# A change to a kernel

A Trainium2 kernel in Tile. Each change is traced through the code before it is run; then its result is given, and at the end why.

## The inputs

From the reference program:

~~~python
D_MODEL = 1024
BATCH = 1
SEQ = 256
DEPTH = 2
D_MIX = D_MODEL
D_RG = D_MIX // 2
RG_BLOCKS = 8
RG_BLOCK_W = D_RG // RG_BLOCKS
CONV_W = 4
RG_C = 8.0
GLA_HEADS = 4
GLA_VD = D_MIX - D_RG
GLA_KD = GLA_VD // 2
GLA_DK = GLA_KD // GLA_HEADS
GLA_DV = GLA_VD // GLA_HEADS
GLA_RANK = 16
GLA_TAU = 16.0
GLA_CHUNK = 64
D_IN = 2 * D_RG + 2 * GLA_KD + 2 * GLA_VD + GLA_RANK
D_FF = 2816
N_EXPERTS = 8
TOP_K = 2
N_DENSE = (DEPTH + 1) // 2
N_MOE = DEPTH // 2
EPS = 1e-6
kernel_name = "hybrid_rglru_gla_moe_adaln_trunk"
_drawn_inputs = setup_inputs
def setup_inputs(seed: int = 0) -> dict:
    key = jax.random.key(seed)
    ks = jax.random.split(key, 32)
    def nrm(k, shape, scale):
        return scale * jax.random.normal(k, shape, jnp.float32)
    a0 = jax.random.uniform(ks[13], (DEPTH, D_RG), jnp.float32, 0.9, 0.999)
    a_root = a0 ** (1.0 / RG_C)
    rg_lambda = jnp.log(a_root) - jnp.log1p(-a_root)
    return {
        "x": nrm(ks[0], (BATCH, SEQ, D_MODEL), 1.0),
        "c": nrm(ks[1], (BATCH, D_MODEL), 1.0),
        "ada_w": nrm(ks[2], (DEPTH, D_MODEL, 6 * D_MODEL), 0.5 * D_MODEL ** -0.5),
        "ada_b": nrm(ks[3], (DEPTH, 6 * D_MODEL), 0.01),
        "norm_mix_g": 1.0 + nrm(ks[4], (DEPTH, D_MODEL), 0.05),
        "norm_ffn_g": 1.0 + nrm(ks[5], (DEPTH, D_MODEL), 0.05),
        "w_in": nrm(ks[6], (DEPTH, D_MODEL, D_IN), D_MODEL ** -0.5),
        "rg_conv_w": nrm(ks[7], (DEPTH, CONV_W, D_RG), CONV_W ** -0.5),
        "rg_conv_b": nrm(ks[8], (DEPTH, D_RG), 0.01),
        "rg_wa": nrm(ks[9], (DEPTH, RG_BLOCKS, RG_BLOCK_W, RG_BLOCK_W), RG_BLOCK_W ** -0.5),
        "rg_ba": nrm(ks[10], (DEPTH, D_RG), 0.01),
        "rg_wx": nrm(ks[11], (DEPTH, RG_BLOCKS, RG_BLOCK_W, RG_BLOCK_W), RG_BLOCK_W ** -0.5),
        "rg_bx": nrm(ks[12], (DEPTH, D_RG), 0.01),
        "rg_lambda": rg_lambda,
        "gla_wg2": nrm(ks[14], (DEPTH, GLA_RANK, GLA_KD), GLA_RANK ** -0.5),
        "gla_bg": nrm(ks[15], (DEPTH, GLA_KD), 0.1),
        "gla_norm_g": 1.0 + nrm(ks[16], (DEPTH, GLA_DV), 0.05),
        "w_out": nrm(ks[17], (DEPTH, D_MIX, D_MODEL), D_MIX ** -0.5),
        "ffn_w1": nrm(ks[18], (N_DENSE, D_MODEL, D_FF), D_MODEL ** -0.5),
        "ffn_w3": nrm(ks[19], (N_DENSE, D_MODEL, D_FF), D_MODEL ** -0.5),
        "ffn_w2": nrm(ks[20], (N_DENSE, D_FF, D_MODEL), D_FF ** -0.5),
        "router_w": nrm(ks[21], (N_MOE, D_MODEL, N_EXPERTS), D_MODEL ** -0.5),
        "moe_w1": nrm(ks[22], (N_MOE, N_EXPERTS, D_MODEL, D_FF), D_MODEL ** -0.5),
        "moe_w3": nrm(ks[23], (N_MOE, N_EXPERTS, D_MODEL, D_FF), D_MODEL ** -0.5),
        "moe_w2": nrm(ks[24], (N_MOE, N_EXPERTS, D_FF, D_MODEL), D_FF ** -0.5),
        "final_g": 1.0 + nrm(ks[25], (D_MODEL,), 0.05),
    }
def setup_inputs(seed=0):
    import zlib
    import numpy as np
    out = dict(_drawn_inputs(seed))
    spreads = {}
    factors = {'rg_conv_b': 4.403, 'rg_ba': 64.0, 'rg_bx': 44.518, 'gla_bg': 3.915, 'gla_norm_g': 3.926}
    for name, (base, spread) in spreads.items():
        noise = np.random.default_rng([zlib.crc32(name.encode()), seed]).standard_normal(out[name].shape)
        drawn = base * np.exp(spread * noise) if base else spread * noise
        out[name] = __import__('jax').numpy.asarray(drawn.astype(out[name].dtype))
    for name, factor in factors.items():
        out[name] = (out[name] * factor).astype(out[name].dtype)
    return out
~~~

## The kernel

This version passes the check below. Parts that the changes do not touch are left out, as marked.

~~~python
from contextlib import ExitStack
import concourse.bass as bass
import concourse.tile as tile
from concourse import mybir
from concourse._compat import with_exitstack
from concourse.masks import make_identity
F32 = mybir.dt.float32
F32R = mybir.dt.float32r
BF16 = mybir.dt.bfloat16
I32 = mybir.dt.int32
AF = mybir.ActivationFunctionType
ALU = mybir.AluOpType
AX = mybir.AxisListType
PSUM = bass.MemoryType.PSUM
P = 128
SEQ, D, DEPTH = 256, 1024, 2
NT = SEQ // P
KD = D // P
DFF = 2816
KF = DFF // P
NE = 8
EPS = 1e-6
TAU = 16.0
RAW_BUFS = 6
SPLIT_BUFS = 5
HOLD = 5
_COLS = {}
def _plan_cols():
    off = 0
    for name, n in (
        ("nmg", 16), ("nfg", 16), ("cT", 8), ("convw", 32), ("convb", 8), ("ba", 8),
        ("bx", 8), ("lam", 8), ("bg", 4), ("glag", 2), ("rw", 64),
    ):
        _COLS[name] = (off, n)
        off += n
    return off
NCOLS = _plan_cols()
@with_exitstack
# ... lines 39 to 59 left out
):
    nc = tc.nc
    pe, dve, act, pool = nc.tensor, nc.vector, nc.scalar, nc.gpsimd
    cst = ctx.enter_context(tc.tile_pool(name="cst", bufs=1))
    wk = ctx.enter_context(tc.tile_pool(name="wk", bufs=2))
    rawp = ctx.enter_context(tc.tile_pool(name="rawp", bufs=RAW_BUFS))
    splp = ctx.enter_context(tc.tile_pool(name="splp", bufs=SPLIT_BUFS))
    front = ctx.enter_context(ExitStack())
    pre = front.enter_context(tc.tile_pool(name="pre", bufs=1))
    psa = ctx.enter_context(tc.tile_pool(name="psa", bufs=4, space=PSUM))
    psb = ctx.enter_context(tc.tile_pool(name="psb", bufs=2, space=PSUM))
    psm = ctx.enter_context(tc.tile_pool(name="psm", bufs=2, space=PSUM))
    uid = [0]
    def nm(s):
        uid[0] += 1
        return f"{s}{uid[0]}"
    def pa():
        return psa.tile([P, 512], F32, tag="a", name=nm("pa"))
    def pb():
        return psb.tile([P, 512], F32, tag="b", name=nm("pb"))
    def pm():
        return psm.tile([P, 512], F32, tag="m", name=nm("pm"))
    def const(shape, dt, name, pl=cst):
        return pl.tile(shape, dt, tag=name, name=name)
    def load(ap):
        t = rawp.tile([P, 2048], F32, tag="raw", name=nm("raw"))
        nc.sync.dma_start(t[:], ap)
        return t
    def split(src, n=1024):
        hi = splp.tile([P, 1024], F32R, tag="whi", name=nm("whi"))
        lo = splp.tile([P, 1024], F32R, tag="wlo", name=nm("wlo"))
        with ExitStack() as order:
            if held["n"] > 0:
                held["n"] -= 1
                for i in held["behind"]:
                    order.enter_context(tc.issue_after(i.ins))
            act.activation(hi[:, :n], src, AF.Copy)
            dve.tensor_tensor(lo[:, :n], src, hi[:, :n].bitcast(F32), op=ALU.subtract)
        return hi, lo
    held = {"n": 0, "behind": []}
    def hold(n, *behind):
        held.update(n=n, behind=list(behind))
    def mm3(ps, l_hi, l_lo, r_hi, r_lo, first, last):
        pe.matmul(ps, l_hi, r_hi, start=first, stop=False)
        pe.matmul(ps, l_hi, r_lo, start=False, stop=False)
        pe.matmul(ps, l_lo, r_hi, start=False, stop=last)
    cv = const([P, NCOLS], F32, "cv")
    act.dma_start(cv[:], cols)
    xs = const([P, NT, D], F32, "xs")
    def col(name, i, n=1):
        o = _COLS[name][0] + i
        return cv[:, o:o + n]
    ident = const([P, P], F32, "ident")
# ... lines 113 to 129 left out
    act.activation(e_[:], lam, AF.Abs)
    act.activation(e_[:], e_[:], AF.Exp, scale=-1.0)
    dve.tensor_scalar(s_[:], e_[:], 2.0, None, op0=ALU.add)
    dve.reciprocal(s_[:], s_[:])
# ... lines 134 to 145 left out
    pool.memset(ones[:], 1.0)
    keep = const([P, SEQ], F32, "keep", pre)
    pool.memset(keep[:], 1.0)
    pool.memset(keep[:].rearrange("p (c i) -> p c i", i=64)[:, :, 0:1], 0.0)
# ... lines 150 to 156 left out
    def transpose(o, i):
        pe.transpose(o, i, ident[:i.shape[0], :i.shape[0]])
    gate_m = const([P, D], F32, "gate_m", pre)
    gate_f = const([P, D], F32, "gate_f")
    mod = {}
    def ada_group(layer, g, on_dve=False):
        bias = pre.tile([P, 512], F32, tag="abias", name=nm("abias"), bufs=2)
        for j in range(4):
            o = g * 2048 + j * 512
            act.dma_start(bias[32 * j:32 * j + 32, :],
                          ada_b[layer:layer + 1, o:o + 512].to_broadcast([32, 512]))
        if on_dve:
            acc = cst.tile([P, 2048], F32, tag="xn", name=nm("aacc"))
        else:
            ps = pb()
        for k in range(KD):
            w = load(ada_w[layer, k * P:(k + 1) * P, g * 2048:(g + 1) * 2048])
            if on_dve:
                if k == 0:
                    dve.tensor_scalar(acc[:], w[:], cs[:, 0:1], None, op0=ALU.mult)
                else:
                    dve.scalar_tensor_tensor(acc[:], w[:], cs[:, k:k + 1], acc[:], op0=ALU.mult, op1=ALU.add)
            else:
                for j in range(4):
                    pe.matmul(ps[32 * j:32 * j + 32, :], cact[:, k, :], w[:, j * 512:(j + 1) * 512],
                              start=(k == 0), stop=(k == KD - 1))
            if k < KD - 1:
                yield
        if on_dve:
            ps = pm()
            for j in range(4):
                pe.matmul(ps[32 * j:32 * j + 32, :], ones[:, 0:32], acc[:, j * 512:(j + 1) * 512],
                          start=True, stop=True)
        row = wk.tile([P, 512], F32, tag="arow", name=nm("arow"))
        dve.tensor_tensor(row[:], ps[:], bias[:], op=ALU.add)
        kinds = (("sh_m", "sc_m"), ("gt_m", "sh_f"), ("sc_f", "gt_f"))[g]
        if any(kd[:2] != "gt" for kd in kinds):
            tp = pm()
            tv = tp[:].rearrange("p (b j) -> p b j", b=4)
            for b in range(4):
                transpose(tv[:, b, :], row[:, b * P:(b + 1) * P])
            for v, kd in enumerate(kinds):
                if kd[:2] == "gt":
                    continue
                m = cst.tile([P, KD], F32, tag=f"{kd}{layer}", name=f"{kd}{layer}")
                for jj in range(2):
                    c0 = 32 * (2 * v + jj)
                    dve.tensor_copy(m[:, 4 * jj:4 * jj + 4].unsqueeze(2), tv[:, :, c0:c0 + 1])
                if kd[:2] == "sc":
                    gn = col("nmg" if kd == "sc_m" else "nfg", 8 * layer, 8)
                    dve.scalar_tensor_tensor(m[:], m[:], 1.0, gn, op0=ALU.add, op1=ALU.mult)
                mod[kd, layer] = m
        for v, kd in enumerate(kinds):
            if kd[:2] == "gt":
                rows[kd, layer] = (row, 64 * v)
        yield
    rows = {}
    def spread(kind, layer, use):
        row, c0 = rows[kind, layer]
        for jj in range(2):
            bp = pm()
            pe.matmul(bp[:], ident[:, c0 + 32 * jj:c0 + 32 * jj + 1].to_broadcast([P, P]), row[:],
                      start=True, stop=True)
            use(slice(jj * 512, (jj + 1) * 512), bp[:])
    def gate(kind, layer, dst):
        spread(kind, layer, lambda s, v: act.activation(dst[:, s], v, AF.Copy))
    queue = []
    def fill(n):
        while n > 0 and queue:
            if next(queue[0], "end") == "end":
                queue.pop(0)
            else:
                n -= 1
    def rest():
        fill(1000)
    def rms(t):
        ss = wk.tile([P, 2], F32, tag=f"ss{t}", name=nm("ss"))
        for c in range(2):
            s = slice(c * 512, (c + 1) * 512)
            junk = wk.tile([P, 512], F32, tag="s", name=nm("junk"))
            sq = act.activation(junk[:], xs[:, t, s], AF.Square, accum_out=ss[:, c:c + 1])
        rs = wk.tile([P, 1], F32, tag=f"rs{t}", name=nm("rs"))
        dve.tensor_scalar(rs[:], ss[:, 0:1], ss[:, 1:2], D * EPS, op0=ALU.add, op1=ALU.add)
        pool.tensor_tensor(rs[:], rs[:], mhalf[:, 0:1], op=ALU.pow)
        return rs, sq
    def norm():
        dg = []
        for t in range(NT):
            rs, sq = rms(t)
            dg.append(pre.tile([P, P], F32, tag=f"dg{t}", name=nm("dg")))
            dd = dve.tensor_scalar(dg[t][:], ident[:], rs[:], 32.0, op0=ALU.mult, op1=ALU.mult)
        hold(HOLD, sq, dd)
        return dg
    def modulated(dg, a, b, use):
        for k in range(0, KD, 2):
            tp = pm()
            tv = tp[:].rearrange("p (k t) -> p k t", k=2)
            for kk in range(2):
                for t in range(NT):
                    pe.matmul(tv[:, kk, t * P:(t + 1) * P], xs[:, t, (k + kk) * P:(k + kk + 1) * P], dg[t][:],
                              start=True, stop=True)
            h = pre.tile([P, 2, SEQ], F32, tag="h32", name=nm("h32"), bufs=2)
            for kk in range(2):
                act.activation(h[:, kk, :], tv[:, kk, :], AF.Identity,
                               bias=b[:, k + kk:k + kk + 1], scale=a[:, k + kk:k + kk + 1])
            use(k, h)
    def hi_lo_into(hi, lo):
        def use(k, h):
            dve.tensor_copy(hi[:, k:k + 2, :], h[:])
            dve.tensor_tensor(lo[:, k:k + 2, :], h[:], hi[:, k:k + 2, :].bitcast(F32), op=ALU.subtract)
        return use
    def wide(tag):
        return cst.tile([P, KD, SEQ], F32R, tag=tag, name=nm(tag))
    def load_fill(ap, n):
        t = load(ap)
        fill(n)
        return t
    def stationary_pair(ps, unit, h_hi, h_lo):
        parts = [split(unit[:, 0:1024]), split(unit[:, 1024:2048])]
        pv = ps.rearrange("p (b t) -> p b t", b=2)
        for b in range(2):
            for k in range(KD):
                hi, lo = parts[k // 4]
                o = (k % 4) * 256 + b * P
                wh, wl = hi[:, o:o + P], lo[:, o:o + P]
                pe.matmul(pv[:, b, :], wh, h_hi[:, k, :], start=(k == 0), stop=False)
                pe.matmul(pv[:, b, :], wh, h_lo[:, k, :], start=False, stop=False)
                pe.matmul(pv[:, b, :], wl, h_hi[:, k, :], start=False, stop=(k == KD - 1))
        return pv
    def residual(units, l_hi, l_lo, gate, n_fill=0):
        acc = [[pb(), pb()], [pa(), pa()]]
        n = 2 * len(units)
        def add(k0, parts, t, c):
            for i, (hi, lo) in enumerate(parts):
                k = k0 + i
                mm3(acc[t][c][:], l_hi[:, k, t * P:(t + 1) * P], l_lo[:, k, t * P:(t + 1) * P],
                    hi[:, c * 512:(c + 1) * 512], lo[:, c * 512:(c + 1) * 512], k == 0, k == n - 1)
        def parts_of(u):
            w = load(units[u])
            if u % 2 == 0:
                fill(n_fill)
            return [split(w[:, i * 1024:(i + 1) * 1024]) for i in range(2)]
        for u in range(len(units) - 2):
            for i, p in enumerate(parts_of(u)):
                for t in range(NT):
                    for c in range(2):
                        add(2 * u + i, [p], t, c)
        parts = parts_of(len(units) - 2) + parts_of(len(units) - 1)
        for t in range(NT):
            for c in range(2):
                add(n - 4, parts, t, c)
                s = slice(c * 512, (c + 1) * 512)
                y = pre.tile([P, 512], F32, tag="y", name=nm("y"), bufs=2)
                dve.tensor_tensor(y[:], acc[t][c][:], gate[:, s], op=ALU.mult)
                dve.tensor_tensor(xs[:, t, s], xs[:, t, s], y[:], op=ALU.add)
    def mixer(layer, per_unit, before_out):
        dg = norm()
        h_hi, h_lo = wide("wide_hi"), wide("wide_lo")
        modulated(dg, mod["sc_m", layer], mod["sh_m", layer], hi_lo_into(h_hi, h_lo))
        with tc.tile_pool(name=f"mix{layer}", bufs=1) as mp:
            def mt(shape, name, dt=F32):
                return mp.tile(shape, dt, tag=name, name=f"{name}{layer}")
            bda, bdx = mt([P, 4, P], "bda"), mt([P, 4, P], "bdx")
            for bd, w in ((bda, wa), (bdx, wx)):
                pool.memset(bd[:], 0.0)
                for p in range(2):
                    act.dma_start(bd[64 * p:64 * p + 64, :, 64 * p:64 * p + 64],
                                  w[layer, p::2].rearrange("g d e -> d g e"))
            wg = mt([16, 256], "wg")
            act.dma_start(wg[:], wg2[layer])
            fw = mt([P, P], "fl")
            act.dma_start(fw[:], winf[layer])
            fp = mt([P, 2, P], "gg", F32R)
            fhi, flo = fp[:, 0, :], fp[:, 1, :]
            act.activation(fhi, fw[:], AF.Copy)
            dve.tensor_tensor(flo, fw[:], fhi.bitcast(F32), op=ALU.subtract)
            ps = pa()
            for k in range(KD):
                mm3(ps[:16, :SEQ], fhi[:, 16 * k:16 * k + 16], flo[:, 16 * k:16 * k + 16],
                    h_hi[:, k, :], h_lo[:, k, :], k == 0, k == KD - 1)
            fl = mt([16, SEQ], "fl")
            act.activation(fl[:], ps[:16, :SEQ], AF.Copy)
            ps = pa()
            pv = ps[:].rearrange("p (b t) -> p b t", b=2)
            for b in range(2):
                pe.matmul(pv[:, b, :], wg[:, b * P:(b + 1) * P], fl[:], start=True, stop=True)
            ya, lf, cum = mt([P, 2, SEQ], "ya"), mt([P, 2, SEQ], "lf"), mt([P, 2, SEQ], "cum")
            for b in range(2):
                bgc = col("bg", 2 * layer + b)
                act.activation(ya[:, b, :], pv[:, b, :], AF.Abs, bias=bgc)
                dve.tensor_scalar(lf[:, b, :], pv[:, b, :], bgc, 0.0, op0=ALU.add, op1=ALU.min)
            act.activation(ya[:], ya[:], AF.Exp, scale=-1.0)
            act.activation(ya[:], ya[:], AF.Ln, bias=one[:])
            dve.tensor_tensor(lf[:], lf[:], ya[:], op=ALU.subtract)
            for b in range(2):
                dve.tensor_tensor_scan(cum[:, b, :], keep[:], lf[:, b, :], 0.0, op0=ALU.mult, op1=ALU.add)
            def chunks(t):
                return t[:].rearrange("p b (c i) -> p (b c) i", i=64)
            e1, e2, e3, e4 = (mt([P, 2, SEQ], f"e{i}") for i in range(4))
            cc = chunks(cum)
            dve.tensor_tensor(chunks(ya), cc, cc[:, :, 31:32].to_broadcast([P, 8, 64]), op=ALU.subtract)
            dve.tensor_tensor(chunks(lf), cc, cc[:, :, 63:64].to_broadcast([P, 8, 64]), op=ALU.subtract)
            act.activation(e1[:], ya[:], AF.Exp, scale=1.0 / TAU)
# ... lines 360 to 430 left out
            for g in range(4):
                dve.tensor_tensor_scan(i_[:, g, :], r_[:, g, :], u[:, g, :], 0.0, op0=ALU.mult, op1=ALU.add)
            def natural(u0, dst, func):
                ps = [pa(), pa()]
                for i in range(2):
# ... lines 436 to 447 left out
            vg = cst.tile([P, NT, D], F32, tag="xn", name=nm("vg"))
# ... lines 449 to 473 left out
            for h in range(2):
                r = slice(64 * h, 64 * h + 64)
                for t in range(NT):
                    for b in range(2):
                        for c in (2 * t, 2 * t + 1):
                            pe.matmul(ov[h][64 * (c % 2):64 * (c % 2) + 64, t, b, :],
                                      qint[r, b, c * 64:(c + 1) * 64], sta[r, c, b, :],
                                      start=True, stop=False)
                        pe.matmul(ov[h][:, t, b, :], st[:, h, 2 * b + t, :],
                                  v[:, t, (2 * b + h) * P:(2 * b + h + 1) * P], start=False, stop=True)
            on = mt([P, NT, 4, P], "on")
            onp = on[:].rearrange("p t (b h) e -> p h t b e", h=2)
# ... lines 486 to 490 left out
            dve.tensor_scalar(ss[:], ss[:], 1.0 / P, EPS, op0=ALU.mult, op1=ALU.add)
            rs = mt([P, 8], "ors")
            pool.tensor_tensor(rs[:], ss[:], mhalf[:], op=ALU.pow)
            rsv = rs[:].rearrange("p (h t b) -> p h t b", h=2, t=2)
            for h in range(2):
                for t in range(NT):
                    dve.tensor_tensor(onp[:, h, t], ov[h][:, t],
                                      rsv[:, h, t].unsqueeze(2).to_broadcast([P, 2, P]), op=ALU.mult)
            natural(8, gl, AF.Silu)
            onf = on[:].rearrange("p t h e -> p t (h e)")
            dve.tensor_tensor(onf, onf, gl, op=ALU.mult)
            m_hi, m_lo = wide("wide_hi"), wide("wide_lo")
            dve.tensor_tensor(gg[:], gg[:], i_[:], op=ALU.mult)
            act.activation(m_hi[:, 0:4, :], gg[:], AF.Copy)
            dve.tensor_tensor(m_lo[:, 0:4, :], gg[:], m_hi[:, 0:4, :].bitcast(F32), op=ALU.subtract)
            gcol = col("glag", layer)
            for b in range(2):
                tp = pm()
                tv = tp[:].rearrange("p (h t) -> p h t", h=2)
                for h in range(2):
                    for t in range(NT):
                        transpose(tv[:, h, t * P:(t + 1) * P], on[:, t, 2 * b + h, :])
                o = slice(4 + 2 * b, 6 + 2 * b)
                act.activation(m_hi[:, o, :], tv, AF.Copy, scale=gcol)
                dve.scalar_tensor_tensor(m_lo[:, o, :], tv, gcol, m_hi[:, o, :].bitcast(F32),
                                         op0=ALU.mult, op1=ALU.subtract)
            rest()
            gate("gt_m", layer, gate_m)
            before_out()
            residual([wout[layer, i] for i in range(4)], m_hi, m_lo, gate_m)
    def dense(layer, per_unit):
        dg = norm()
        h_hi, h_lo = wide("wide_hi"), wide("wide_lo")
        modulated(dg, mod["sc_f", layer], mod["sh_f", layer], hi_lo_into(h_hi, h_lo))
        gate("gt_f", layer, gate_f)
        fill(8)
        with tc.tile_pool(name="ffn", bufs=1) as fp:
            a_hi = fp.tile([P, KF, SEQ], F32R, tag="a_hi", name="a_hi")
            a_lo = fp.tile([P, KF, SEQ], F32R, tag="a_lo", name="a_lo")
            for u in range(11):
                p1, p3 = pa(), pa()
                stationary_pair(p1[:], load(f1[u]), h_hi, h_lo)
                s = wk.tile([P, 512], F32, tag="s", name=nm("s"))
                act.activation(s[:], p1[:], AF.Silu)
                stationary_pair(p3[:], load_fill(f3[u], per_unit), h_hi, h_lo)
                dve.tensor_tensor(s[:], s[:], p3[:], op=ALU.mult)
                o = slice(2 * u, 2 * u + 2)
                sv = s[:].rearrange("p (b t) -> p b t", b=2)
                act.activation(a_hi[:, o, :], sv, AF.Copy)
                dve.tensor_tensor(a_lo[:, o, :], sv, a_hi[:, o, :].bitcast(F32), op=ALU.subtract)
            residual([f2[i] for i in range(11)], a_hi, a_lo, gate_f, n_fill=1)
        rest()
    ready = {}
    def router_set():
        layer = DEPTH - 1
        A, B = mod["sc_f", layer], mod["sh_f", layer]
        ab = cst.tile([P, NT, D], F32, tag="xn", name="ab")
        for i, (m, scale) in enumerate(((A, 32.0), (B, 1.0))):
            for q in range(2):
                bp = pm()
                for kk in range(4):
                    k = 4 * q + kk
                    pe.matmul(bp[:, kk * P:(kk + 1) * P], m[:, k:k + 1].to_broadcast([P, P]), ident[:],
                              start=True, stop=True)
                act.activation(ab[:, i, q * 512:(q + 1) * 512], bp[:], AF.Copy, scale=scale)
        gate("gt_f", layer, gate_f)
        rw = col("rw", 0, 64).rearrange("p (k e) -> p k e", k=KD)
        rwa = const([P, KD, NE], F32, "rwa")
        dve.tensor_tensor(rwa[:], rw, A[:].unsqueeze(2).to_broadcast([P, KD, NE]), op=ALU.mult)
        lb_ps = pm()
        for k in range(KD):
            pe.matmul(lb_ps[:, :NE], B[:, k:k + 1].to_broadcast([P, P]), rw[:, k, :],
                      start=(k == 0), stop=(k == KD - 1))
        lb = const([P, NE], F32, "lb")
        dve.tensor_copy(lb[:], lb_ps[:, :NE])
        ready.update(a=ab[:, 0, :], b=ab[:, 1, :], rwa=rwa, lb=lb)
    def experts():
        a_b, b_b, rwa, lb = ready["a"], ready["b"], ready["rwa"], ready["lb"]
        front.close()
        ep = ctx.enter_context(tc.tile_pool(name="moe", bufs=1, reuse_waits="tile"))
        def et(shape, name, dt=F32, bufs=1):
            return ep.tile(shape, dt, tag=name, name=nm(name), bufs=bufs)
        l = et([P, NT, NE], "l")
        y = et([P, NT, D], "y")
        t_hi = et([P, NT, D], "t_hi", F32R)
        t_lo = et([P, NT, D], "t_lo", F32R)
        xT = cst.tile([P, KD, SEQ], F32, tag="wide_hi", name=nm("xT"))
        for t in range(NT):
            for q in range(2):
                tp = pm()
                tv = tp[:].rearrange("p (k s) -> p k s", k=4)
                for kk in range(4):
                    k = 4 * q + kk
                    transpose(tv[:, kk, :], xs[:, t, k * P:(k + 1) * P])
                o = xT[:, 4 * q:4 * q + 4, t * P:(t + 1) * P]
                act.activation(o, tv, AF.Copy)
            rs, sq = rms(t)
            lg = pa()
            for k in range(KD):
                pe.matmul(lg[:, :NE], xT[:, k, t * P:(t + 1) * P], rwa[:, k, :],
                          start=(k == 0), stop=(k == KD - 1))
            dve.tensor_scalar(l[:, t, :], lg[:, :NE], rs[:], 32.0, op0=ALU.mult, op1=ALU.mult)
            dve.tensor_tensor(l[:, t, :], l[:, t, :], lb[:], op=ALU.add)
            dve.scalar_tensor_tensor(y[:, t, :], xs[:, t, :], rs[:], a_b, op0=ALU.mult, op1=ALU.mult)
            dve.tensor_tensor(y[:, t, :], y[:, t, :], b_b, op=ALU.add)
            act.activation(t_hi[:, t, :], y[:, t, :], AF.Copy)
            dve.tensor_tensor(t_lo[:, t, :], y[:, t, :], t_hi[:, t, :].bitcast(F32), op=ALU.subtract)
        tri8 = et([P, NE, NE], "tri8")
        pool.memset(tri8[:], 1.0)
        pool.affine_select(tri8[:], tri8[:], pattern=[[1, NE], [-1, NE]], compare_op=ALU.is_gt, fill=0.0,
                           base=0, channel_multiplier=0)
        gt_, eq_ = et([P, NT, NE, NE], "gt_"), et([P, NT, NE, NE], "eq_")
        le = l[:].unsqueeze(3).to_broadcast([P, NT, NE, NE])
        lj = l[:].unsqueeze(2).to_broadcast([P, NT, NE, NE])
        dve.tensor_tensor(eq_[:], lj, le, op=ALU.is_equal)
        dve.tensor_tensor(eq_[:], eq_[:], tri8[:].unsqueeze(1).to_broadcast([P, NT, NE, NE]), op=ALU.mult)
        dve.tensor_tensor(gt_[:], lj, le, op=ALU.is_gt)
        dve.tensor_tensor(gt_[:], gt_[:], eq_[:], op=ALU.add)
        rank = et([P, NT, NE], "rank")
        dve.tensor_reduce(rank[:], gt_[:], axis=AX.X, op=ALU.add)
        sel = et([P, NT, NE], "sel")
        dve.tensor_scalar(sel[:], rank[:], 2.0, None, op0=ALU.is_lt)
        selb = et([P, NT, NE], "selb", BF16)
        dve.tensor_copy(selb[:], sel[:])
        mx = et([P, NT], "mx")
        dve.tensor_reduce(mx[:], l[:], axis=AX.X, op=ALU.max)
        gates = et([P, NT, NE], "gates")
        dve.tensor_tensor(gates[:], l[:], mx[:].unsqueeze(2).to_broadcast([P, NT, NE]), op=ALU.subtract)
        act.activation(gates[:], gates[:], AF.Exp)
        dve.tensor_tensor(gates[:], gates[:], sel[:], op=ALU.mult)
        den = et([P, NT], "den")
        dve.tensor_reduce(den[:], gates[:], axis=AX.X, op=ALU.add)
        dve.reciprocal(den[:], den[:])
        dve.tensor_tensor(gates[:], gates[:], den[:].unsqueeze(2).to_broadcast([P, NT, NE]), op=ALU.mult)
        tri, oneb = et([P, P], "tri", BF16), et([P, P], "oneb", BF16)
        pool.memset(tri[:], 1.0)
        pool.affine_select(tri[:], tri[:], pattern=[[1, P]], compare_op=ALU.is_gt, fill=0.0,
                           base=0, channel_multiplier=-1)
        pool.memset(oneb[:], 1.0)
        pp = pm()
        pv = pp[:, :NT * NE].rearrange("p (t e) -> p t e", t=NT)
        pe.matmul(pv[:, 0, :], tri[:], selb[:, 0, :], start=True, stop=True)
        pe.matmul(pv[:, 1, :], oneb[:], selb[:, 0, :], start=True, stop=False)
        pe.matmul(pv[:, 1, :], tri[:], selb[:, 1, :], start=False, stop=True)
        pos = et([P, NT, NE], "pos")
        dve.scalar_tensor_tensor(pos[:], pv, 1.0, sel[:], op0=ALU.add, op1=ALU.mult)
        iota_i = et([P, P], "iota_i", I32)
        pool.iota(iota_i[:], pattern=[[1, P]], base=1, channel_multiplier=0)
        iota = et([P, P], "iota")
        dve.tensor_copy(iota[:], iota_i[:])
        def one_hot(oh, of, e):
            for t in range(NT):
                i = dve.tensor_scalar(oh[:, t, :], iota[:], of[:, t, e:e + 1], None, op0=ALU.is_equal)
            return i
        def turned(oh, dt):
            tp = pm()
            tv = tp[:, :SEQ].rearrange("p (t s) -> p t s", t=NT)
            for t in range(NT):
                transpose(tv[:, t, :], oh[:, t, :].bitcast(F32))
            o = et([P, NT, P], "oht", dt, bufs=3)
            act.activation(o[:], tv, AF.Copy)
            return o
        xe = {}
        def prepare(e):
            oh = et([P, NT, 2, P], "oh", F32R)
            for i in range(2):
                oi = one_hot(oh[:, :, i, :], pos, e + i)
            if e == 0:
                hold(HOLD, oi)
            x_hi, x_lo = wide("wide_hi"), wide("wide_lo")
            for k in range(0, KD, 2):
                for src, dst in ((t_hi, x_hi), (t_lo, x_lo)):
                    gp = pm()
                    gv = gp[:].rearrange("p (k s) -> p k s", k=2)
                    for kk in range(2):
                        for t in range(NT):
                            pe.matmul(gv[:, kk, :], src[:, t, (k + kk) * P:(k + kk + 1) * P],
                                      oh[:, t].rearrange("p i s -> p (i s)"), start=(t == 0), stop=(t == NT - 1))
                    if dst is x_lo:
                        dve.tensor_copy(dst[:, k:k + 2, :], gv)
                    else:
                        act.activation(dst[:, k:k + 2, :], gv, AF.Copy)
            for i in range(2):
                xe[e + i] = (x_hi[:, :, i * P:(i + 1) * P], x_lo[:, :, i * P:(i + 1) * P],
                             turned(oh[:, :, i, :], F32R))
        a_hi = et([P, KF, P], "a_hi", F32R)
        a_lo = et([P, KF, P], "a_lo", F32R)
        def turn(c, a):
            n = 4 if c < 5 else 2
            tp = pm()
            tv = tp[:].rearrange("p (b s) -> p b s", b=4)
            for b in range(n):
                transpose(tv[:, b, :], a[:, b * P:(b + 1) * P])
            o = slice(4 * c, 4 * c + n)
            act.activation(a_hi[:, o, :], tv[:, :n, :], AF.Copy)
            dve.tensor_tensor(a_lo[:, o, :], tv[:, :n, :], a_hi[:, o, :].bitcast(F32), op=ALU.subtract)
        def inner(e, c):
            x_hi, x_lo, _ = xe[e]
            p1, p3 = pa(), pa()
            if c < 5:
                n = 512
                for h in range(2):
                    for ps, w_ in ((p1, m1), (p3, m3)):
                        w = load(w_[e, 2 * c + h])
                        for j in range(2):
                            hi, lo = split(w[:, j * 1024:(j + 1) * 1024])
                            for kk in range(2):
                                k = 4 * h + 2 * j + kk
                                mm3(ps[:], x_hi[:, k, :], x_lo[:, k, :], hi[:, kk * 512:(kk + 1) * 512],
                                    lo[:, kk * 512:(kk + 1) * 512], k == 0, k == KD - 1)
            else:
                n = 256
                for ps, w_ in ((p1, m1), (p3, m3)):
                    w = load(w_[e, 10])
                    for j in range(2):
                        hi, lo = split(w[:, j * 1024:(j + 1) * 1024])
                        for kk in range(4):
                            k = 4 * j + kk
                            mm3(ps[:, :n], x_hi[:, k, :], x_lo[:, k, :], hi[:, kk * n:(kk + 1) * n],
                                lo[:, kk * n:(kk + 1) * n], k == 0, k == KD - 1)
            a = wk.tile([P, 512], F32, tag="s", name=nm("s"))
            act.activation(a[:, :n], p1[:, :n], AF.Silu)
# ... lines 713 to 716 left out
            def add(k, part, c):
                s = slice(c * 512, (c + 1) * 512)
                mm3(acc[c][:], a_hi[:, k, :], a_lo[:, k, :], part[0][:, s], part[1][:, s], k == 0, k == KF - 1)
# ... lines 720 to 731 left out
        def scatter(e, acc):
            oht = xe[e][2]
            ob = cst.tile([P, NT, D], F32R, tag="xn", name=nm("ob"))
            for c in range(2):
# ... lines 736 to 740 left out
                else:
                    o = wk.tile([P, 512], F32, tag="s", name=nm("o"))
# ... lines 743 to 757 left out
        for e in range(NE):
            last = None
            for c in range(6):
                a = inner(e, c)
                if c == 0 and done is not None:
                    scatter(*done)
                if last is not None:
                    turn(c - 1, last)
                last = a
                if c == 2 and e == 0:
                    pos2 = et([P, NT, NE], "pos2")
                    dve.tensor_scalar(pos2[:], pos[:], -float(P), None, op0=ALU.add)
                    cnt_ps = pm()
                    for t in range(NT):
                        pe.matmul(cnt_ps[:, :NE], oneb[:], selb[:, t, :], start=(t == 0), stop=(t == NT - 1))
                    cnt = et([P, 1], "cnt")
                    dve.tensor_reduce(cnt[:], cnt_ps[:, :NE], axis=AX.X, op=ALU.max)
                    dve.tensor_scalar(cnt[:], cnt[:], float(P), None, op0=ALU.is_gt)
                    over = et([P, 1], "over", I32)
                    dve.tensor_copy(over[:], cnt[:])
                if c == 2 and e == NE - 1:
                    for t in range(NT):
                        dve.tensor_tensor(y[:, t, :], y[:, t, :], gate_f[:], op=ALU.mult)
                        dve.tensor_tensor(xs[:, t, :], xs[:, t, :], y[:, t, :], op=ALU.add)
                    fgt = et([P, D], "y")
                    act.dma_start(fgt[:], fg.to_broadcast([P, D]))
                    act.activation(fgt[:], fgt[:], AF.Copy, scale=32.0)
            turn(5, last)
            if e % 2 == 1 and e + 1 < NE:
# ... lines 787 to 790 left out
        with tc.If(flag > 0):
            for e in range(NE):
                oh = et([P, NT, P], "oh")
                one_hot(oh, pos2, e)
                h = cst.tile([P, KD, P], F32, tag="wide_hi", name=nm("xo"))
                for q in range(2):
                    gp = pm()
                    gv = gp[:].rearrange("p (k s) -> p k s", k=4)
                    for kk in range(4):
                        k = 4 * q + kk
                        for i, src in enumerate((t_hi, t_lo)):
                            for t in range(NT):
                                pe.matmul(gv[:, kk, :], src[:, t, k * P:(k + 1) * P].bitcast(F32), oh[:, t, :],
                                          start=(i + t == 0), stop=(i + t == NT))
                    act.activation(h[:, 4 * q:4 * q + 4, :], gv, AF.Copy)
                oht = turned(oh, F32)
                aT = et([P, KF, P], "a_hi")
                for c in range(6):
                    n = 512 if c < 5 else 256
                    nk = 4 if c < 5 else 8
                    p1, p3 = pa(), pa()
                    for hh in range(KD // nk):
                        for ps, w_ in ((p1, m1), (p3, m3)):
                            w = load(w_[e, 2 * c + hh])
                            for kk in range(nk):
                                k = nk * hh + kk
                                pe.matmul(ps[:, :n], h[:, k, :], w[:, kk * n:(kk + 1) * n],
                                          start=(k == 0), stop=(k == KD - 1))
                    a = wk.tile([P, 512], F32, tag="s", name=nm("s"))
                    act.activation(a[:, :n], p1[:, :n], AF.Silu)
                    dve.tensor_tensor(a[:, :n], a[:, :n], p3[:, :n], op=ALU.mult)
                    nb = n // P
                    tp = pm()
                    tv = tp[:].rearrange("p (b s) -> p b s", b=4)
                    for b in range(nb):
                        transpose(tv[:, b, :], a[:, b * P:(b + 1) * P])
                    act.activation(aT[:, 4 * c:4 * c + nb, :], tv[:, :nb, :], AF.Copy)
                acc = [pb(), pb()]
                for u in range(11):
                    w = load(m2[e, u])
# ... lines 831 to 835 left out
                for c in range(2):
                    s = slice(c * 512, (c + 1) * 512)
                    o = wk.tile([P, 512], F32, tag="s", name=nm("oo"))
                    dve.tensor_tensor(o[:], acc[c][:], gate_f[:, s], op=ALU.mult)
                    for t in range(NT):
                        sp = pm()
                        pe.matmul(sp[:], oht[:, t, :], o[:], start=True, stop=True)
                        dve.scalar_tensor_tensor(xs[:, t, s], sp[:], gates[:, t, e:e + 1], xs[:, t, s],
                                                 op0=ALU.mult, op1=ALU.add)
        o = et([P, NT, D], "t_lo")
        for t in range(NT):
            rs, _ = rms(t)
            dve.scalar_tensor_tensor(o[:, t, :], xs[:, t, :], rs[:], fgt[:], op0=ALU.mult, op1=ALU.mult)
            nc.sync.dma_start(out[t * P:(t + 1) * P, :], o[:, t, :])
    first = ada_group(0, 0)
    for _ in range(5):
        next(first)
    nc.sync.dma_start(xs[:], x.rearrange("(b p) d -> p b d", p=P))
    for _ in first:
        pass
    queue += [ada_group(0, 1), ada_group(0, 2)]
    mixer(0, 2, lambda: None)
    queue += [ada_group(1, 0), ada_group(1, 1, True), ada_group(1, 2, True)]
    dense(0, 1)
    mixer(1, 0, router_set)
    experts()
def _layouts(np, a):
    f = np.ascontiguousarray
    def cols8(v):
        v = v.reshape(-1, P)
        return v.T
    def k_units(w, cols):
        w = w.reshape(KD, P, -1, 256)
        return w.transpose(2, 1, 0, 3).reshape(-1, P, 2048)
    def half_units(w):
        w = w.reshape(2, 4, P, -1, 512)
        return w.transpose(3, 0, 2, 1, 4).reshape(-1, P, 2048)
    def row_units(w):
        return w.reshape(-1, 2, P, 1024).transpose(0, 2, 1, 3).reshape(-1, P, 2048)
# ... lines 875 to 880 left out
    def win_units(w):
        return np.concatenate([
            k_units(w[:, 1280:1536], 256),
            k_units(w[:, 1024:1280], 256),
            k_units(w[:, 0:512], 512),
            half_units(w[:, 1536:2048]),
            k_units(w[:, 512:1024], 512),
            half_units(w[:, 2048:2560]),
        ])
    def moe_units(w):
        return np.concatenate([half_units(w[:, :2560]), k_units(w[:, 2560:], 256)])
    return {
        "x": f(a["x"].reshape(SEQ, D)),
        "cols": f(cols),
        "ada_w": f(a["ada_w"]),
        "ada_b": f(a["ada_b"]),
        "win": np.stack([win_units(w) for w in a["w_in"]]),
        "winf": f(a["w_in"][:, :, 2560:].reshape(DEPTH, KD, P, 16).transpose(0, 2, 1, 3).reshape(DEPTH, P, P)),
        "wa": f(a["rg_wa"]),
        "wx": f(a["rg_wx"]),
# ... lines 901 to 910 left out
def kernel(**inputs):
# ... lines 912 to 919 left out
    for name, a in laid.items():
        arrays[f"in_{name}_dram"] = a
        args.append(nc.dram_tensor(f"in_{name}_dram", a.shape, _mybir.dt.from_np(a.dtype), kind="ExternalInput").ap())
    args.append(nc.dram_tensor("out_0_dram", (SEQ, D), F32, kind="ExternalOutput").ap())
# ... lines 924 to 928 left out
~~~

## The check

Each version is built for the chip and then run in the instruction-level simulator with its race detector on. The run must end, and the outputs must be finite and agree with the reference within bounds. A version can fail by a data race, a semaphore race, a deadlock, NaN or inf, wrong values, a read of memory that it has not written, or a refusal by the build. The simulator fills memory that was never written with NaN and refuses most reads of bytes that still belong to an earlier tile. Tile gives a tile its slot at its first write; tiles of one tag take their slots in the order in which the code first writes them, while other ready work may be reordered; a deadlock over slots is found when the kernel is built. The race detector takes semaphore waits and drains, with what follows from them, as order. Queue order serves between TensorE's matmuls and transposes, except in the row-tile case below; on another engine it does not order a compute instruction's write after an earlier compute instruction's read, whatever the distance. It also counts as data races, when nothing orders them, two engines on one PSUM bank and 32-partition quadrant, reads included; two matmuls from different row tiles of one tiling mode into one bank and quadrant; and two Pool instructions in which different Q7 cores both read or both write the same 16 partitions, the cores being counted from each operand's start partition. A wait on an engine's compute instruction covers its earlier compute instructions. Most reads of SBUF or PSUM bytes last written under another tensor's name are refused, padding included.

## Change 1, to the kernel above

~~~diff
--- before.py
+++ after.py
@@ -23,7 +23,8 @@
 TAU = 16.0
 RAW_BUFS = 6
 SPLIT_BUFS = 5
-HOLD = 5
+HOLD_N = 0
+HOLD_E = 4
 _COLS = {}
 def _plan_cols():
     off = 0
@@ -168,7 +169,7 @@
         if on_dve:
             acc = cst.tile([P, 2048], F32, tag="xn", name=nm("aacc"))
         else:
-            ps = pb()
+            ps = pm() if layer else pb()
         for k in range(KD):
             w = load(ada_w[layer, k * P:(k + 1) * P, g * 2048:(g + 1) * 2048])
             if on_dve:
@@ -245,7 +246,7 @@
             rs, sq = rms(t)
             dg.append(pre.tile([P, P], F32, tag=f"dg{t}", name=nm("dg")))
             dd = dve.tensor_scalar(dg[t][:], ident[:], rs[:], 32.0, op0=ALU.mult, op1=ALU.mult)
-        hold(HOLD, sq, dd)
+        hold(HOLD_N, sq, dd)
         return dg
     def modulated(dg, a, b, use):
         for k in range(0, KD, 2):
@@ -309,10 +310,11 @@
                 y = pre.tile([P, 512], F32, tag="y", name=nm("y"), bufs=2)
                 dve.tensor_tensor(y[:], acc[t][c][:], gate[:, s], op=ALU.mult)
                 dve.tensor_tensor(xs[:, t, s], xs[:, t, s], y[:], op=ALU.add)
-    def mixer(layer, per_unit, before_out):
+    def mixer(layer, per_unit, after_norm):
         dg = norm()
         h_hi, h_lo = wide("wide_hi"), wide("wide_lo")
         modulated(dg, mod["sc_m", layer], mod["sh_m", layer], hi_lo_into(h_hi, h_lo))
+        after_norm()
         with tc.tile_pool(name=f"mix{layer}", bufs=1) as mp:
             def mt(shape, name, dt=F32):
                 return mp.tile(shape, dt, tag=name, name=f"{name}{layer}")
@@ -516,7 +518,6 @@
                                          op0=ALU.mult, op1=ALU.subtract)
             rest()
             gate("gt_m", layer, gate_m)
-            before_out()
             residual([wout[layer, i] for i in range(4)], m_hi, m_lo, gate_m)
     def dense(layer, per_unit):
         dg = norm()
@@ -539,20 +540,11 @@
                 act.activation(a_hi[:, o, :], sv, AF.Copy)
                 dve.tensor_tensor(a_lo[:, o, :], sv, a_hi[:, o, :].bitcast(F32), op=ALU.subtract)
             residual([f2[i] for i in range(11)], a_hi, a_lo, gate_f, n_fill=1)
-        rest()
+            rest()
     ready = {}
     def router_set():
         layer = DEPTH - 1
         A, B = mod["sc_f", layer], mod["sh_f", layer]
-        ab = cst.tile([P, NT, D], F32, tag="xn", name="ab")
-        for i, (m, scale) in enumerate(((A, 32.0), (B, 1.0))):
-            for q in range(2):
-                bp = pm()
-                for kk in range(4):
-                    k = 4 * q + kk
-                    pe.matmul(bp[:, kk * P:(kk + 1) * P], m[:, k:k + 1].to_broadcast([P, P]), ident[:],
-                              start=True, stop=True)
-                act.activation(ab[:, i, q * 512:(q + 1) * 512], bp[:], AF.Copy, scale=scale)
         gate("gt_f", layer, gate_f)
         rw = col("rw", 0, 64).rearrange("p (k e) -> p k e", k=KD)
         rwa = const([P, KD, NE], F32, "rwa")
@@ -563,9 +555,10 @@
                       start=(k == 0), stop=(k == KD - 1))
         lb = const([P, NE], F32, "lb")
         dve.tensor_copy(lb[:], lb_ps[:, :NE])
-        ready.update(a=ab[:, 0, :], b=ab[:, 1, :], rwa=rwa, lb=lb)
+        ready.update(rwa=rwa, lb=lb)
     def experts():
-        a_b, b_b, rwa, lb = ready["a"], ready["b"], ready["rwa"], ready["lb"]
+        A, B = mod["sc_f", DEPTH - 1], mod["sh_f", DEPTH - 1]
+        rwa, lb = ready["rwa"], ready["lb"]
         front.close()
         ep = ctx.enter_context(tc.tile_pool(name="moe", bufs=1, reuse_waits="tile"))
         def et(shape, name, dt=F32, bufs=1):
@@ -575,6 +568,7 @@
         t_hi = et([P, NT, D], "t_hi", F32R)
         t_lo = et([P, NT, D], "t_lo", F32R)
         xT = cst.tile([P, KD, SEQ], F32, tag="wide_hi", name=nm("xT"))
+        rss = []
         for t in range(NT):
             for q in range(2):
                 tp = pm()
@@ -591,10 +585,7 @@
                           start=(k == 0), stop=(k == KD - 1))
             dve.tensor_scalar(l[:, t, :], lg[:, :NE], rs[:], 32.0, op0=ALU.mult, op1=ALU.mult)
             dve.tensor_tensor(l[:, t, :], l[:, t, :], lb[:], op=ALU.add)
-            dve.scalar_tensor_tensor(y[:, t, :], xs[:, t, :], rs[:], a_b, op0=ALU.mult, op1=ALU.mult)
-            dve.tensor_tensor(y[:, t, :], y[:, t, :], b_b, op=ALU.add)
-            act.activation(t_hi[:, t, :], y[:, t, :], AF.Copy)
-            dve.tensor_tensor(t_lo[:, t, :], y[:, t, :], t_hi[:, t, :].bitcast(F32), op=ALU.subtract)
+            rss.append(rs)
         tri8 = et([P, NE, NE], "tri8")
         pool.memset(tri8[:], 1.0)
         pool.affine_select(tri8[:], tri8[:], pattern=[[1, NE], [-1, NE]], compare_op=ALU.is_gt, fill=0.0,
@@ -656,20 +647,28 @@
             for i in range(2):
                 oi = one_hot(oh[:, :, i, :], pos, e + i)
             if e == 0:
-                hold(HOLD, oi)
+                hold(HOLD_E, oi)
+            if e == 0:
+                for t in range(NT):
+                    dve.tensor_scalar(y[:, t, :], xs[:, t, :], rss[t][:], 32.0, op0=ALU.mult, op1=ALU.mult)
+                    act.activation(t_hi[:, t, :], y[:, t, :], AF.Copy)
+                    dve.tensor_tensor(t_lo[:, t, :], y[:, t, :], t_hi[:, t, :].bitcast(F32), op=ALU.subtract)
             x_hi, x_lo = wide("wide_hi"), wide("wide_lo")
             for k in range(0, KD, 2):
-                for src, dst in ((t_hi, x_hi), (t_lo, x_lo)):
-                    gp = pm()
-                    gv = gp[:].rearrange("p (k s) -> p k s", k=2)
-                    for kk in range(2):
+                gp = pm()
+                gv = gp[:].rearrange("p (k s) -> p k s", k=2)
+                for kk in range(2):
+                    for i, src in enumerate((t_hi, t_lo)):
                         for t in range(NT):
                             pe.matmul(gv[:, kk, :], src[:, t, (k + kk) * P:(k + kk + 1) * P],
-                                      oh[:, t].rearrange("p i s -> p (i s)"), start=(t == 0), stop=(t == NT - 1))
-                    if dst is x_lo:
-                        dve.tensor_copy(dst[:, k:k + 2, :], gv)
-                    else:
-                        act.activation(dst[:, k:k + 2, :], gv, AF.Copy)
+                                      oh[:, t].rearrange("p i s -> p (i s)"),
+                                      start=(i + t == 0), stop=(i + t == NT))
+                h = et([P, 2, SEQ], "h32", bufs=2)
+                for kk in range(2):
+                    act.activation(h[:, kk, :], gv[:, kk, :], AF.Identity,
+                                   bias=B[:, k + kk:k + kk + 1], scale=A[:, k + kk:k + kk + 1])
+                dve.tensor_copy(x_hi[:, k:k + 2, :], h[:])
+                dve.tensor_tensor(x_lo[:, k:k + 2, :], h[:], x_hi[:, k:k + 2, :].bitcast(F32), op=ALU.subtract)
             for i in range(2):
                 xe[e + i] = (x_hi[:, :, i * P:(i + 1) * P], x_lo[:, :, i * P:(i + 1) * P],
                              turned(oh[:, :, i, :], F32R))
@@ -802,7 +801,9 @@
                             for t in range(NT):
                                 pe.matmul(gv[:, kk, :], src[:, t, k * P:(k + 1) * P].bitcast(F32), oh[:, t, :],
                                           start=(i + t == 0), stop=(i + t == NT))
-                    act.activation(h[:, 4 * q:4 * q + 4, :], gv, AF.Copy)
+                    for kk in range(4):
+                        k = 4 * q + kk
+                        act.activation(h[:, k, :], gv[:, kk, :], AF.Identity, bias=B[:, k:k + 1], scale=A[:, k:k + 1])
                 oht = turned(oh, F32)
                 aT = et([P, KF, P], "a_hi")
                 for c in range(6):
@@ -855,7 +856,7 @@
         pass
     queue += [ada_group(0, 1), ada_group(0, 2)]
     mixer(0, 2, lambda: None)
-    queue += [ada_group(1, 0), ada_group(1, 1, True), ada_group(1, 2, True)]
+    queue += [ada_group(1, 0), ada_group(1, 1, True), ada_group(1, 2)]
     dense(0, 1)
     mixer(1, 0, router_set)
     experts()
~~~

### Trace

1. Hunks in order.
   - `HOLD` becomes `HOLD_N = 0` and `HOLD_E = 4`.
   - The PE path of `ada_group` takes `pm()` for layer 1.
   - `norm` calls `hold(0, ...)`.
   - `mixer` runs its callback after `modulated` instead of before `residual`.
   - `rest()` in `dense` moves inside the `ffn` pool.
   - `router_set` loses `ab` (tag `xn`) and four `pm` tiles.
   - `experts` takes `A` and `B` from `mod` and keeps `rs` in `rss`.
   - `y`, `t_hi` and `t_lo` are written in `prepare(0)`.
   - The gather sums hi and lo in one bank, then goes through the new tag `h32` (2 bufs) with scale A and bias B.
   - The overflow branch applies A and B per k.
   - `ada_group(1, 2)` leaves the DVE path.

2. `HOLD_N = 0`: `split` tests `if held["n"] > 0`, so no edge is added. The removed edges were same-engine issue order (`tc.issue_after`), not data waits. Could a split now take a slot and block the norm? A split needs a raw tile and a `whi`/`wlo` slot. The norm instructions (`Square`, `dg`, `h32`, `hi`/`lo`) need neither. The matmuls that free those slots depend on the norm, and nothing in the norm depends on a split, so there is no cycle. `HOLD_E` puts four splits behind `oi`, a DVE instruction traced earlier, so that edge points backward.

3. PSUM slots for `ps = pm() if layer else pb()`. Each generator yields 7 times inside the k loop and once at the end, 8 in all. In `dense`, `fill(8)` finishes (1,0). The eleven `load_fill(f3[u], 1)` calls give (1,1) u=0..7, then (1,2) three steps at u=8, 9, 10. In `residual`, fills come at u=0, 2, 4, 6, 8, which are steps 4 to 8. At u=10 the generator ends and is popped. So (1,2) is open while `acc` holds both `pb` and two `pa` banks. Its `ps` sits in tag `m`, which has 2 slots.

4. Who else wants tag `m` while `ps` of (1,2) is open? The `p1`/`p3` tiles are `pa`, and the gate of `gt_f` layer 0 came before `fill(8)`. The pair's own `tp = pm()` is first written by the transposes of `row`, after `ps` has been read into `row`. For (1,1), `ps = pm()` and `tp` are first written before the `ps` of (1,2). The peak is at most two of two, and each `ps` drains without waiting on its own `tp`. Total banks remain 4+2+2 = 8.

5. Is the PE path legal for group 2? Outputs are `ps[32 * j:32 * j + 32, :]`, 512 fp32 columns, one bank. Operands are `cact[:, k, :]` and an F32 raw slice, exactly those of (1,0) inside the same `dense`, so `cact` is written and live there. Each j has its own quadrant, and the Trainium skill's PSUM page says `first_mm` clears only the bank × quadrants written, so four interleaved groups do not clear one another. All use the full 128 rows, so no different row tiles meet. The sum over partitions gives the same value as the `ones` reduction.

6. Raw slots with the changed consumer: at u=8 of `residual`, `w = load(...)` precedes the ada load, and the ada matmuls wait only for their own DMA and for `ps`. Six raw slots hold these two and are released by ACT/DVE splits and by PE. No loop forms.

7. `arow` has 2 slots: the layer 1 rows (1,1) and (1,2) stay live. Row (1,0) is finished before (1,1)'s is written, and the layer 0 rows are read by `gate` in mixer(0) and in `dense` before `fill(8)`. Then `gt_f` is read in the early `router_set` and `gt_m` later. No third `arow` is requested in mixer(1).

8. Early `router_set`: it needs `mod["sc_f", 1]`, `mod["sh_f", 1]` and `rows["gt_f", 1]`. All were created by step 3 before `dense` returned. It overwrites `gate_f`, whose last layer 0 reader is the dense residual; Tile tracks that write after read. Mixer(1) uses only `gate_m`. `ab` would have held `xn` against `vg`, but it is gone. `rest()` inside the `with` finds an empty queue.

9. `experts`: `A` and `B` are `cst` tiles with their own tags, so `front.close()` leaves them intact. `rss` holds `wk` tiles `rs0` and `rs1`, each with 2 bufs; the next `rms(t)` is at the output, after `prepare(0)`. `xs` is still unchanged when y is computed, since the printed additions to it in `experts` come at e=7, c=2 or later. `sq` and `junk` are unaffected.

10. y serves later as an accumulator (`y * gate_f`, added to `xs`). Could the late write of y damage it? `scatter(*done)` first runs at e=1, c=0, and x_hi must exist for `inner(0, 0)`, so `prepare(0)` precedes it. In the passing code y also held a normed activation before the first scatter. The exact scatter lines and the call of `prepare(0)` are left out, so they are not guessed at. The printed readers of `t_hi`/`t_lo` are all in or after `prepare`.

11. Gather flags: for each kk the order of (i,t) is (0,0), (0,1), (1,0), (1,1), so i+t is 0, 1, 1, 2. Start fires only on the first and stop (`== NT`, 2) only on the last. The kk=0 group is complete before the kk=1 start clears the bank's bits, and its data stay. N = 256 fp32 per group, 2 KiB for both.

12. Values: the old value was `xs*rs*32*A + B`, then the gather. The new one is `gather(xs*rs*32)*A + B`, with A and B indexed by feature, which is the partition of `gv`. `B[:, k + kk:k + kk + 1]` matches. A used slot gets the same value. An empty slot gets B rather than 0: finite, and the transposed one-hot has a zero row for it, so nothing is scattered. hi+lo is summed in fp32, then split afresh into `x_hi`/`x_lo`, so accuracy holds. The overflow branch makes the same change with `gv[:, kk, :]` of 128 columns, and all eight k are covered. Logits still come from `rwa` and `lb`.

13. `h32`: ACT writes both kk halves (512 fp32) before DVE reads `h[:]`, all under one name, and two slots rotate over four trips. ACT reads PSUM and writes SBUF, which is legal; `tensor_copy` into F32R matches `hi_lo_into`. Each `h` is freed after the `x_lo` subtract. x_hi in `wide_hi` waits for `xT`'s readers, the logit matmuls, which do not depend on it.

14. Space: 4 KiB is added to `moe`. Raw 48 KiB, split 40, wk about 8, cst about 32, moe about 58 with `h32`: about 186 of the 208 KiB usable. The sum is not close to the limit.

15. Weighing: no fault was found on the printed lines. The riskiest new access is the tag `m` bank kept open by `ada_group(1, 2)` through `residual`. It closes because no other `pm()` is called there except its own `tp`. Next is the reuse of y, whose first scatter comes after `prepare(0)`. The residual doubt lies in the left-out scatter lines and in scheduling without the hold. The forecast is that the check will be passed.

Verdict before the run: it passes the check (chance of passing: 85 in 100).

### Result

The version passed the check.

## Why change 1 passed

A near version deadlocked:

~~~text
DeadlockException: Deadlock detected!
Tile whi379_2958 (needed by I-2960, InstActivation from kernel.py::97) is waiting for a slot of tag 'whi' of pool 'splp' (bufs=5); all of that tag's slots are held by whi366_2880, whi368_2884, whi371_2914, whi373_2918, whi377_2954.
Tile pb361_2869 (needed by I-2891, InstMatmult from kernel.py::104) is waiting for a slot of tag 'b' of pool 'psb' (bufs=2); all of that tag's slots are held by pb326_2544, pb360_2868.
Tile raw408_3168 (needed by I-3169, InstDMACopy from kernel.py::87) is waiting for a slot of tag 'raw' of pool 'rawp' (bufs=6); all of that tag's slots are held by raw375_2946, raw381_2986, raw386_3020, raw392_3060, raw397_3094, raw403_3134.
[cut]
~~~

From that version to this one:

~~~diff
--- before.py
+++ after.py
@@ -170,5 +170,5 @@
             acc = cst.tile([P, 2048], F32, tag="xn", name=nm("aacc"))
         else:
-            ps = pb()
+            ps = pm() if layer else pb()
         for k in range(KD):
             w = load(ada_w[layer, k * P:(k + 1) * P, g * 2048:(g + 1) * 2048])
~~~

The risky place is `ada_group(1, 2)`, which now runs on the PE path and keeps its `ps` open across `residual`.

`fill(8)` takes the eight steps of (1,0). Eleven single fills then take all eight of (1,1) and three of (1,2). The other five come inside `residual` at u = 0, 2, 4, 6, 8. There `acc = [[pb(), pb()], [pa(), pa()]]` needs both slots of tag `b`.

With `ps = pb()` the near version stopped: `pb361` waits while `pb326` and `pb360` hold the two slots. Counting the `nm` names back from `whi366`, the first split of `residual`, makes `pb360`/`pb361` the two tiles of `acc[0]` and `pb326` the `ps` opened at u = 8 of the eleven fills. The `add` for `acc[0][1]` cannot start, so splits keep all five `whi` slots and raw tiles keep all six `raw` slots. The last ada load, at u = 8, which would finish `ps`, queues behind `raw408`.

`ps = pm() if layer else pb()` breaks that ring. In `residual` tag `m` is used only by the generator itself: `ps`, then `tp`, at most two of two slots, and `tp` needs only `row`, already computed from `ps`.

The rule, that a tile takes its slot at first write and a ring over slots is fatal, comes from the stated build check and the message.

On a chip. No chip run of this version is shown, and a pass in the simulator leaves that open.

The trace in hindsight. The forecast was right. Steps 3 and 4 decided it: the fill count puts (1,2) open across `residual`, and tag `m` has room for it.

Step 14 is false: "cst about 32". `xs`, `xn`, `wide_hi` and `wide_lo` take 8 KiB each and `gate_f` 4, so at least 36 KiB before `ident`, `cv` and smaller tiles. "about 186" is then at least 190 KiB, still under 208.

Step 6 closed "No loop forms" without following the ring over `raw`, `whi` and `b` that the near version shows. Step 10 took the start of `done` and the scatter accumulation from left-out lines. The pass settles the doubts over scheduling without the norm hold and over the reuse of `y`, for the simulator and this input.

To carry over. When a generator that keeps a PSUM accumulator open is interleaved with other code, count its steps to see which code it spans, and check that its tag still has a slot beside every accumulator that code holds open.
